# A change to a kernel

A Trainium2 kernel in raw Bass. Each change is traced through the code before it is run; then its result is given, and at the end why.

## The inputs

From the reference program:

~~~python
D_MODEL = 1024
BATCH = 1
SEQ = 256
DEPTH = 2
GRID_W = 64
NA_HEADS = 8
NA_HEAD_DIM = 64
NA_WIDTH = NA_HEADS * NA_HEAD_DIM
NA_WIN_R = 8
NA_WIN_C = 16
DA_HEADS = 4
DA_HEAD_DIM = 64
DA_V_DIM = 2 * DA_HEAD_DIM
DA_WIDTH = DA_HEADS * DA_V_DIM
MIX_WIDTH = NA_WIDTH + DA_WIDTH
IN_COLS = 4 * NA_WIDTH + 4 * DA_WIDTH
Q_BLOCK = 128
T5_BUCKETS = 32
T5_MAX_EXACT = 8
T5_MAX_DIST = 128
NORM_EPS = 1e-6
SUBLN_EPS = 1e-5
N_A_LAYERS = DEPTH // 2
N_B_LAYERS = DEPTH - N_A_LAYERS
POOL_WINDOWS = (2, 4, 8, 16)
N_POOL_GROUPS = len(POOL_WINDOWS)
POOL_GROUP = D_MODEL // N_POOL_GROUPS
HEAD_DIM = 128
N_HEADS = D_MODEL // HEAD_DIM
MOBA_BLOCK = 256
MOBA_TOPK = 3
Q_CHUNK = 64
D_FF = ((8 * D_MODEL // 3 + 255) // 256) * 256
ROPE_THETA = 10000.0
EPS = 1e-6
N_SUBLAYERS = 3
N_MOD = 3 * N_SUBLAYERS
MACARON_WEIGHT = 0.5
_drawn_inputs = setup_inputs
def setup_inputs(seed=0):
    out = dict(first_inputs(seed))
    for name, value in second_inputs(seed + 1).items():
        if name != "x":
            out[name + "_2"] = value
    return out
def setup_inputs(seed=0):
    import zlib
    import numpy as np
    out = dict(_drawn_inputs(seed))
    spreads = {}
    factors = {'norm_g': 5.13,
     'na_rpb': 4.675,
     'subln_g': 8.0,
     'final_g': 4.998,
     'kv_norm_2': 5.571,
     'k_norm_2': 8.0,
     'q_norm_2': 8.0}
    for name, (base, spread) in spreads.items():
        noise = np.random.default_rng([zlib.crc32(name.encode()), seed]).standard_normal(out[name].shape)
        drawn = base * np.exp(spread * noise) if base else spread * noise
        out[name] = __import__('jax').numpy.asarray(drawn.astype(out[name].dtype))
    for name, factor in factors.items():
        out[name] = (out[name] * factor).astype(out[name].dtype)
    return out
~~~

## The kernel

This version passes the check below. Parts that the changes do not touch are left out, as marked.

~~~python
import math
from contextlib import ExitStack
import numpy as np
import concourse.bass as bass
from concourse import mybir
ALU = mybir.AluOpType
ACT = mybir.ActivationFunctionType
AX = mybir.AxisListType
F32 = mybir.dt.float32
F32R = mybir.dt.float32r
P = 128
D = 1024
T = 256
NT = T // P
KC = D // P
DEPTH = 2
HEADS_NA, DH_NA = 8, 64
HEADS_DA, DV_DA = 4, 128
GRID_W, WIN_R, WIN_C = 64, 8, 16
# ... lines 20 to 25 left out
RAW, RING = 6, 4
BIASES = 2
EPS, SUB_EPS = 1e-6, 1e-5
NEG = -1e30
N_VEC = 20
# ... lines 31 to 40 stand in the diff
W_IN_ORDER = (2048, 2560, 3072, 0, 512, 1024, 3584, 1536)
IN_GROUPS = (("q", "b"), ("k", "b"), ("v", "b"), ("q", "a"), ("k", "a"), ("v", "a"), ("g", "b"), ("g", "a"))
class Signals:
# ... lines 44 to 46 left out
    def sem(self, kind):
        if kind not in self.sems:
            self.sems[kind] = self.ctx.enter_context(self.nc.semaphore(kind))
        return self.sems[kind]
    def inc(self, kind, *key):
        self.count[kind] = self.count.get(kind, 0) + 1
        assert (kind, key) not in self.seen, (kind, key)
        self.seen[kind, key] = self.count[kind]
        return self.sem(kind), 1
    def same(self, kind, key, other, other_key):
        self.seen[kind, key] = (other, self.seen[other, other_key])
    def at(self, kind, *key):
        assert not self.known or (kind, key) in self.known, (kind, key)
        value = self.known.get((kind, key), 1)
        if isinstance(value, tuple):
            kind, value = value
        return self.sem(kind), value
# ... lines 64 to 71 left out
    units, first = [], {}
    def column_groups(name, w, groups):
        first[name] = len(units)
# ... lines 75 to 79 left out
        first[name] = len(units)
# ... lines 81 to 84 left out
        column_groups(("up", layer, i), ffn_in[layer, i],
                      [((g * GC, (g + 1) * GC), (DFF + g * GC, DFF + (g + 1) * GC)) for g in range(NG)])
        row_pairs(("down", layer, i), ffn_out[layer, i])
    for layer in range(DEPTH):
# ... lines 89 to 105 left out
def fill_step(k):
    if k < 6:
        return {4: 4, 5: 6}[k]
    return 4 * ((k - 2) // 2) if k % 2 == 0 else 4 * ((k - 3) // 2) + 1
# ... lines 110 to 113 left out
def program(nc, known, x_in, w_in, w_out, ffn_in, ffn_out, pool_w, w_kv, w_q, w_o, ada_w, kv_ada_w,
            norm_cols, ada_b_cols, c_cols, na_bias, t5_bias, lam_rows, sub_cols, qk_rows,
            pool_cols, rope, causal, window_weights, identity, out):
    units, first = weight_units(w_in, w_out, ffn_in, ffn_out, pool_w, w_kv, w_q, w_o)
    NU = len(units)
    vec_src = ([(ada_w[0], i * D) for i in range(9)] + [(kv_ada_w, 0), (kv_ada_w, D)]
               + [(ada_w[1], i * D) for i in range(9)])
    HALF_SLOTS = KC // 2
    N_ADA = N_VEC * 2 * HALF_SLOTS
# ... lines 123 to 133 stand in the diff
        return ada_after[(2 * v + half) * HALF_SLOTS + HALF_SLOTS - 1]
    HALVES = [(v, half) for v in range(N_VEC) for half in range(2)]
    sum_step, sum_unit = {}, {}
    for v, half in HALVES:
# ... lines 138 to 144 stand in the diff
                e = first[b] + 1
        sum_unit[v, half] = e
    for h in range(2, len(HALVES)):
        if HALVES[h - 2] in sum_unit:
            assert sum_unit[HALVES[h - 2]] + 2 < half_end(*HALVES[h]), HALVES[h]
    vec_end = [sum_unit.get((v, 1), 0) + 4 for v in range(N_VEC)]
    with ExitStack() as ctx:
        S = Signals(ctx, nc, known.get("signals", {}))
        job_bank, acc_bank = Banks(known.get("jobs", {})), Banks(known.get("accs", {}))
# ... lines 154 to 162 left out
        hn = sb("hn", [P, NT, D])
# ... lines 164 to 166 left out
        ident = sb("ident", [P, P])
# ... lines 168 to 174 left out
        lamt = sb("lamt", [P, DEPTH, 8])
        stat = sb("stat", [P, 64])
# ... lines 177 to 185 left out
        with ExitStack() as one:
            qT = {b: sb(f"q{b}T", [P, 4, T], where=one) for b in "ab"}
            kT = {b: sb(f"k{b}T", [P, 4, T], where=one) for b in "ab"}
            vv = {b: sb(f"v{b}", [P, NT, 512], where=one) for b in "ab"}
            gg = {b: sb(f"g{b}", [P, NT, 512], where=one) for b in "ab"}
            lg1 = sb("lg1", [P, 2, NT, T], where=one)
            pr1 = sb("pr1", [P, 4, NT, T], where=one)
            pT1 = sb("pT1", [P, 2, NT, T], where=one)
            bias1 = sb("bias1", [P, BIASES, NT, T], where=one)
# ... lines 195 to 207 left out
        with ExitStack() as four:
# ... lines 209 to 211 left out
            lg2 = sb("lg2", [P, 3, 3 * P], where=four)
# ... lines 213 to 219 left out
        bias_in = [ctx.enter_context(nc.semaphore(f"bias_in{i}")) for i in range(BIASES)]
# ... lines 221 to 231 left out
        def bank(b, n=1):
            return ps[:, b:b + n, :].rearrange("p b c -> p (b c)")
        def st(i, n=1):
            return stat[:, i:i + n]
        NORMS = {"a0": (0, None), "a1": (1, None), "f00": (3, (0, 1)), "pool": (4, (3, 4)),
                 "f01": (5, (6, 7)), "kv": (9, (9, 10)), "f10": (6, (11, 12)), "moba": (7, (14, 15)),
                 "f11": (8, (17, 18))}
# ... lines 239 to 266 stand in the diff
        def half_of(name, half):
            if name in (("y", 0), ("y", 1)) and half == 1:
                return yn_hi[:], yn_lo[:]
# ... lines 270 to 278 left out
        def _(sp):
            sp.dma_start(x[:, 0, :], x_in[0:P, :]).then_inc(x_in_sem[0], 16)
            for u in range(NU):
# ... lines 282 to 284 left out
                into = raw[:, u % RAW, :].rearrange("p (k n) -> p k n", k=parts[0].shape[1])
                at = 0
                for part in parts:
                    n = part.shape[2]
                    sp.dma_start(into[:, :, at:at + n], part).then_inc(raw_in[u % RAW], 16)
# ... lines 290 to 295 left out
                for j in ada_at(u - 1):
                    if j >= ADA_RING:
                        sp.wait_ge(*S.at("ada_used", j - ADA_RING))
                    part, pair = divmod(j, HALF_SLOTS)
                    w, col = vec_src[part // 2]
                    col += 512 * (part % 2)
                    rows = w[2 * pair * P:(2 * pair + 2) * P, col:col + 512].rearrange("(k p) n -> p k n", p=P)
                    sp.dma_start(ada_raw[:, j % ADA_RING], rows).then_inc(ada_in[j % ADA_RING], 16)
# ... lines 304 to 310 left out
        heads_one = [(layer, kind, h) for layer in range(DEPTH)
                     for kind, n in (("da", HEADS_DA), ("na", HEADS_NA)) for h in range(n)]
        @block.gpsimd
        def _(pool):
            pool.memset(minus_half[:], -0.5).then_inc(*S.inc("minus_half_ready"))
            pool.wait_ge(*S.at("minus_half_ready"))
            def rsqrt(at, n, *key):
                pool.wait_ge(*S.at("mean_ready", *key))
                pool.tensor_tensor(st(at, n), st(at, n), minus_half[:, 0:n], ALU.pow).then_inc(
# ... lines 320 to 374 left out
        def _(act):
# ... lines 376 to 385 left out
            def norm_stat(name, t, squares=hn):
                act.wait_ge(*S.at("x_ready", name, t))
                act.activation(squares[:, t, :], x[:, t, :], ACT.Square, accum_out=st(t)).then_inc(
                    *S.inc("squares_ready", name, t))
            def norm_scale(name, t):
                act.wait_ge(*S.at("rsqrt_ready", name, t))
                act.wait_ge(*S.at("squares_ready", name, t))
                act.activation(hn[:, t, :], x[:, t, :], ACT.Copy, scale=st(t)).then_inc(
# ... lines 394 to 400 left out
            def stage_second(name, t, scale, shift, part, kind="xT_done"):
# ... lines 402 to 404 left out
                for k in (2 * part, 2 * part + 1):
                    kk = 4 + k
                    block_ = bank(b)[:, k * P:(k + 1) * P]
                    ins = act.activation(block_, block_, ACT.Identity, scale=scale[:, kk:kk + 1],
                                         bias=shift[:, kk:kk + 1] if shift is not None else 0.0)
# ... lines 410 to 419 left out
            def norm(name, last, front=norm_front):
                scale, shift = norm_cols_of(name)
# ... lines 422 to 430 left out
                stat, scaled = front(name, 1)
# ... lines 432 to 434 left out
                high_halves(name, 1, scale, shift)
            def copy_pT(into, b, width, *key):
                act.wait_ge(*S.at("pT_done", *key))
                act.activation(into, bank(b)[:, 0:width], ACT.Copy).then_inc(*S.inc("pT_ready", *key))
            def row_copy(name):
                for half in range(2):
                    b = job_bank["row", name, half]
                    act.wait_ge(*S.at("row_done", name, half))
# ... lines 443 to 454 stand in the diff
            for into, src in first_consts:
                act.dma_start(into, src).then_inc(first_in, 16)
            act.wait_ge(*S.at("minus_half_ready"))
# ... lines 458 to 466 stand in the diff
                        if i:
# ... lines 468 to 488 stand in the diff
                if layer == 0:
                    act.wait_ge(const_in, N_CONST)
                    act.activation(ccol[:, 1, :], ccol[:, 0, :], ACT.Tanh, scale=0.5).then_inc(*S.inc("c_tanh"))
                    act.wait_ge(*S.at("lambda_dots"))
                    act.activation(lamt[:, :, 2:4], lamt[:, :, 0:2], ACT.Exp).then_inc(*S.inc("lambda_exp"))
                    load_bias(0)
                    load_bias(1)
                for s in range(32):
                    for g in range(8):
                        if s == group_end(g):
                            what, kind = IN_GROUPS[g]
# ... lines 500 to 506 left out
                            elif what == "v":
                                act.activation(vv[kind][:], both, ACT.Copy).then_inc(*S.inc("v_ready", layer, kind))
                            else:
                                act.activation(gg[kind][:], both, ACT.Tanh, scale=0.5).then_inc(
# ... lines 511 to 521 left out
            def final_front(name, t):
                def stat():
                    final_stat(name, t)
                def scaled():
                    act.wait_ge(*S.at("final_scale_ready", t))
                    act.activation(hn[:, t, :], hn[:, t, :], ACT.Copy, scale=st(2 + t)).then_inc(
                        *S.inc("x_hat_ready", name, t))
                return stat, scaled
            def final_stat(name, t):
# ... lines 531 to 533 left out
                act.activation(squares_of_x, x[:, t, :], ACT.Square, accum_out=st(t)).then_inc(
                    *S.inc("squares_ready", "fin", t))
                act.wait_ge(*S.at("xg_ready", t))
                act.activation(squares_of_xg, hn[:, t, :], ACT.Square, accum_out=st(2 + t)).then_inc(
                    *S.inc("squares_ready", name, t))
            def copy_kT(s):
                if s in K_T:
                    g = K_T[s]
                    for pair in range(2):
                        act.wait_ge(*S.at("kT_done", g, pair))
# ... lines 544 to 612 left out
            for s in range(16):
# ... lines 614 to 617 left out
                for g in [g for g in range(4) if group_end(g) == s]:
                    act.wait_ge(*S.at("acc_done", "kv", g, 1))
                    b = acc_bank["kv", g]
                    into = (qk if g < 2 else kvv)[:, :, (g % 2) * 512:(g % 2) * 512 + 512]
                    act.activation(into, ps[:, b:b + 2, :], ACT.Copy).then_inc(*S.inc("kv_copied", g))
                    if g < 2:
                        act.wait_ge(*S.at("kv_copied", g))
                        for t in range(NT):
                            for h in range(4):
                                hh = slice(g * 512 + h * P, g * 512 + (h + 1) * P)
                                ins = act.activation(rot[:, t, hh], qk[:, t, hh], ACT.Square,
                                                     accum_out=st(48 + 8 * g + 4 * t + h))
# ... lines 630 to 643 left out
            for t in range(NT):
# ... lines 645 to 652 left out
                for h in range(NH):
                    ins = act.activation(hn[:, t, h * P:(h + 1) * P], qk[:, t, h * P:(h + 1) * P], ACT.Square,
                                         accum_out=st(48 + h))
                ins.then_inc(*S.inc("head_squares", "q", t))
            fill(o)
            def copy_q2T(quad):
                b = job_bank["q2T", 1, quad]
                act.wait_ge(*S.at("q2T_done", 1, quad))
                act.activation(q2T[:, 4 * quad:4 * quad + 4, P:T], bank(b).rearrange("p (h c) -> p h c", h=4),
                               ACT.Copy).then_inc(*S.inc("q2T_last", quad))
# ... lines 663 to 669 stand in the diff
            copy_q2T(0)
            fill(o + 2)
# ... lines 672 to 675 left out
            for h in range(NH):
                copy_pT(pT2[:, h % 3, :], job_bank["pT", "mb", h], 3 * P, "mb", h)
# ... lines 678 to 689 left out
        def _(dve):
            done, low_done = [0], [0]
            def link(ins):
                n = S.count.get("dve_chain", 0)
                ins.then_inc(*S.inc("dve_chain", n))
                dve.wait_ge(S.sem("dve_chain"), n + 1)
            def reduce_vector(v, half):
                dve.wait_ge(*S.at("ada_sumT_done", v, half))
                b = job_bank["ada", v, half]
                dve.tensor_reduce(mods[:, v, 4 * half:4 * half + 4], bank(b).rearrange("p (k c) -> p k c", k=4),
                                  AX.X, ALU.add).then_inc(*S.inc("ada_reduced", v, half))
# ... lines 701 to 761 left out
            def norm_mean(name, t):
                dve.wait_ge(*S.at("squares_ready", name, t))
                dve.tensor_scalar(st(t), st(t), 1.0 / D, EPS, ALU.mult, ALU.add).then_inc(
# ... lines 765 to 777 left out
            def low_part(name, t, half, kind="xT_done"):
                dve.wait_ge(*S.at("h_hi_ready", name, t, half))
                b = job_bank[kind, name, t, half]
                hi, lo = half_of(name, half)
# ... lines 782 to 785 left out
            def norm(name, last, update):
                scale, shift = norm_cols_of(name)
# ... lines 788 to 803 left out
            def add_update(src, name, gate):
                def update(t):
                    dve.wait_ge(*S.at("acc_done", src, t))
                    b = acc_bank[src, t]
                    if gate:
                        for half in range(2):
                            dve.wait_ge(*S.at("row_ready", gate, half))
                        link(dve.tensor_tensor(bank(b, 2), bank(b, 2), row[:], ALU.mult))
                    dve.tensor_tensor(x[:, t, :], bank(b, 2), x[:, t, :], ALU.add).then_inc(
                        *S.inc("x_ready", name, t))
                return update
            def loaded(t):
                dve.wait_ge(x_in_sem[t], 16)
                dve.tensor_scalar(st(61), st(61), 1.0, None, ALU.mult).then_inc(*S.inc("x_ready", "a0", t))
# ... lines 818 to 831 stand in the diff
                    link(dve.tensor_tensor(lamr[:, layer, 0:4:2, :], lamr[:, layer, 0:4:2, :],
                                           lamr[:, layer, 1:4:2, :], ALU.mult))
                for layer in range(DEPTH):
                    ins = dve.tensor_reduce(lamt[:, layer, 0:2], lamr[:, layer, 0:4:2, :], AX.X, ALU.add)
                ins.then_inc(*S.inc("lambda_dots"))
                for w in range(2):
                    for i, (trig_i, half) in enumerate(((0, 0), (1, 1), (0, 1), (1, 0))):
                        g = qk_norm[:, w, half * 64:half * 64 + 64].unsqueeze(1).broadcast_to([P, NT, 64])
# ... lines 840 to 846 left out
                for layer in range(DEPTH):
                    lam_init = 0.8 - 0.6 * math.exp(-0.3 * layer)
                    link(dve.tensor_tensor(lamt[:, layer, 4:5], lamt[:, layer, 3:4], lamt[:, layer, 2:3],
                                           ALU.subtract))
                    link(dve.tensor_scalar(lamt[:, layer, 4:5], lamt[:, layer, 4:5], -lam_init, None, ALU.add))
                    link(dve.tensor_scalar(subc[:, layer, 4:8], subc[:, layer, 4:8], 0.5 * (1.0 - lam_init), None,
                                           ALU.mult))
                    dve.tensor_scalar(subc[:, layer, 0:4], subc[:, layer, 0:4], 0.5, None, ALU.mult).then_inc(
# ... lines 855 to 885 stand in the diff
                        for m in range(2):
                            if h:
# ... lines 888 to 920 stand in the diff
                        dve.tensor_scalar(st(at, NT), st(at, NT), 1.0 / DV_DA, SUB_EPS, ALU.mult, ALU.add).then_inc(
                            *S.inc("mean_ready", "sub", layer, h))
                        dve.wait_ge(*S.at("rsqrt_ready", "sub", layer, h))
# ... lines 924 to 930 stand in the diff
            link(dve.memset(stat[:], 1.0))
            dve.wait_ge(first_in, N_FIRST)
            for layer in range(DEPTH):
# ... lines 934 to 937 left out
                for s in range(32):
                    for kind, half in (("b", 1), ("a", 0)):
                        if s == GATE_AT[kind]:
# ... lines 941 to 943 left out
                            dve.scalar_tensor_tensor(out=ga[:], in0=ga[:], scalar=1.0, in1=ps[:, b:b + 2, :],
                                                     op0=ALU.add, op1=ALU.mult).then_inc(
# ... lines 946 to 958 left out
            def final_update(t):
# ... lines 960 to 963 left out
                dve.tensor_tensor(hn[:, t, :], x[:, t, :], row[:], ALU.mult).then_inc(*S.inc("xg_ready", t))
# ... lines 965 to 970 left out
                dve.tensor_scalar(st(2 + t), st(2 + t), 1.0 / D, EPS, ALU.mult, ALU.add).then_inc(
                    *S.inc("mean_ready", "f00", t))
                dve.tensor_scalar(x[:, t, :], hn[:, t, :], st(t), None, ALU.mult).then_inc(*S.inc("x_ready", "f00", t))
                dve.wait_ge(*S.at("x_ready", "f00", t))
                dve.wait_ge(*S.at("rsqrt_ready", "f00", t))
                dve.tensor_scalar(st(2 + t), st(2 + t), st(t), None, ALU.mult).then_inc(
# ... lines 977 to 1056 left out
            def head_mean(at, n, *key):
                dve.wait_ge(*S.at("head_squares", *key))
                dve.tensor_scalar(st(at, n), st(at, n), 1.0 / DH, EPS, ALU.mult, ALU.add).then_inc(
# ... lines 1060 to 1089 left out
            for t in range(NT):
# ... lines 1091 to 1100 left out
                dve.tensor_scalar(q_scale[:, t, :], st(48, NH), DH ** -0.5, None, ALU.mult).then_inc(
                    *S.inc("rsqrt_used", "q", t))
                for quad in range(2 if t == 0 else 0):
                    dve.wait_ge(*S.at("q2T_done", t, quad))
                    b = job_bank["q2T", t, quad]
                    dve.tensor_copy(q2T[:, 4 * quad:4 * quad + 4, t * P:(t + 1) * P],
                                    bank(b).rearrange("p (h c) -> p h c", h=4)).then_inc(*S.inc("q2T_ready", t, quad))
            dve.wait_ge(*S.at("rsqrt_used", "q", 1))
            dve.wait_ge(mask_in, 16)
            def mb_logits(h):
# ... lines 1111 to 1117 stand in the diff
                                                   op0=ALU.mult, op1=ALU.add)
                link(ins)
                dve.tensor_reduce(st(rs + 2), lg[:, 0:P], AX.X, ALU.max, negate=True)
# ... lines 1121 to 1127 stand in the diff
                b = job_bank["out", "mb", h]
                for t in range(NT):
                    ins = dve.tensor_scalar(hn[:, t, h * P:(h + 1) * P], bank(b)[:, t * P:(t + 1) * P],
                                            st(rs + t), None, ALU.mult)
                ins.then_inc(*S.inc("y_ready", "mb", h))
# ... lines 1133 to 1153 left out
        def _(pe):
            jobs, uses = [], []
            def job(kind, key, freed):
                n = len(jobs)
                if n >= len(JOB_BANKS):
                    pe.wait_ge(*S.at(*jobs[n - len(JOB_BANKS)]))
                jobs.append(freed)
                b = JOB_BANKS[n % len(JOB_BANKS)]
                job_bank[(kind, *key)] = b
                return b
# ... lines 1164 to 1170 left out
            def half_step(u, t, nk, k_in_lhs, lhs, banks, start, stop, done=None):
                hi, lo = lhs
# ... lines 1173 to 1194 left out
            def ada_sum(v, half):
                pe.wait_ge(*S.at("ada_used", (2 * v + half) * HALF_SLOTS + HALF_SLOTS - 1))
# ... lines 1197 to 1273 left out
            def encoder_work(layer, s):
                for what, h in short_work(layer, s):
                    if what == "ada":
                        ada_sum(*h)
                    elif what == "qkT":
                        pe.wait_ge(*S.at("qk_staged", layer, h))
                        for pair in range(2):
                            b = job("qkT", (layer, h, pair), ("qkT_half" if pair == 0 else "qkT_ready", layer, h))
                            for c in range(2):
                                for t in range(NT):
                                    col = (2 * pair + c) * P
                                    ins = pe.transpose(bank(b)[:, c * T + t * P:c * T + (t + 1) * P],
# ... lines 1286 to 1331 stand in the diff
            pe.wait_ge(first_in, N_FIRST)
            for layer in range(DEPTH):
                name = f"a{layer}"
# ... lines 1335 to 1340 left out
                def freed(g):
                    what, kind = IN_GROUPS[g]
# ... lines 1343 to 1358 left out
            def keys_T(s):
                if s in K_T:
# ... lines 1361 to 1363 left out
                    for pair in range(2):
# ... lines 1365 to 1370 left out
                        ins.then_inc(*S.inc("kT_done", g, pair))
# ... lines 1372 to 1493 left out
    rows = T // GRID_W
# ... lines 1495 to 1518 left out
    def get(name):
        return np.ascontiguousarray(np.asarray(inputs[name]))
# ... lines 1521 to 1564 left out
~~~

## The check

Each version is built for the chip and then run in the instruction-level simulator with its race detector on. The run must end, and the outputs must be finite and agree with the reference within bounds. A version can fail by a data race, a semaphore race, a deadlock, NaN or inf, wrong values, a read of memory that it has not written, or a refusal by the build. The simulator fills memory that was never written with NaN and refuses most reads of bytes that still belong to an earlier tile.

## Change 1, to the kernel above

~~~diff
--- before.py
+++ after.py
@@ -31,10 +31,11 @@
 QUIET = (("pool", ("up", 0, 1)), ("kv", ("up", 1, 0)))
 ADA_RING = 4
 ACT_T = {8: 0, 10: 1, **{4 * g + 2: g - 1 for g in range(3, NG)}}
-K_MEAN, K_ROPE, K_T = {7: 0, 12: 1}, {8: (0, 0), 10: (0, 1), 13: (1, 0), 15: (1, 1)}, {12: 0, 19: 1}
+K_MEAN, K_ROPE, K_T = {7: 0, 12: 1}, {8: (0, 0), 10: (0, 1), 13: (1, 0), 15: (1, 1)}, {17: 0, 21: 1}
 POOL_IN = (0, 5, 7, 9, 10, 11, 12, 13, 14, 15)
 POOL_UP = (0, *range(5, 2 * NG, 2))
-POOL_KV = (0, 5, 7)
+POOL_KV = (0, 3)
+POOL_OUT = (0, 1)
 POOL_DOWN = (1, 3, 5, 7)
 JOB_BANKS = (4, 5, 6)
 ADA_BANK = 7
@@ -123,11 +124,13 @@
     load = np.full(first["q"] - 5, 1.0)
     load[:first["up", 0, 0]] = 0.0
     for layer in range(DEPTH):
-        load[first["in", layer] + 4:first["in", layer] + 16] = 1.6
+        load[first["in", layer] + 4:first["in", layer] + 16] = 1.25
     for a, b in QUIET:
         load[first[a] - 4:first[b] + 2] = 0.5 if a == "pool" else 0.3
     share = np.cumsum(load) / load.sum()
-    ada_after = [int(np.searchsorted(share, (j + 0.5) / N_ADA)) for j in range(N_ADA)]
+    n_early = N_ADA - 2 * HALF_SLOTS
+    ada_after = [int(np.searchsorted(share, (j + 0.5) / n_early)) for j in range(n_early)]
+    ada_after += [first["up", 1, 1] + 3 + 2 * j for j in range(2 * HALF_SLOTS)]
     def ada_at(u):
         return [j for j in range(N_ADA) if ada_after[j] == u]
     def half_end(v, half):
@@ -138,7 +141,7 @@
         e = half_end(v, half)
         if e < first["up", 0, 0]:
             layer = int(e >= first["in", 1])
-            sum_step.setdefault((layer, fill_step(e - first["in", layer]) + 1), []).append((v, half))
+            sum_step.setdefault((layer, fill_step(e - first["in", layer]) + 3), []).append((v, half))
             continue
         for a, b in (*QUIET, (("up", 0, 0), ("up", 0, 0))):
             if first[a] - 4 <= e < first[b] + 2:
@@ -239,28 +242,33 @@
         pool_units = set()
         for layer in range(DEPTH):
             pool_units |= {first["in", layer] + k for k in POOL_IN}
+            pool_units |= {first["out", layer] + k for k in POOL_OUT}
             for i in range(2):
                 pool_units |= {first["up", layer, i] + k for k in POOL_UP}
                 pool_units |= {first["down", layer, i] + k for k in POOL_DOWN}
         pool_units |= {first["kv"] + k for k in POOL_KV} | {first["q"], first["pool"]} | {first["o"] + k for k in range(4)}
         Q_K_T = {6: 0, 8: 1, 17: 3, 20: 4}
         DA_SCORES, DA_DIFF, DA_PT, DA_OUT = (10, 13, 16, 19), (12, 15, 18, 21), (14, 17, 20, 23), (15, 18, 21, 24)
-        NA_SCORES, NA_PT, NA_OUT = (*range(21, 28), 27), tuple(range(23, 31)), (*range(25, 32), 31)
+        NA_PAIRS = HEADS_NA // 2
+        NA_SCORES, NA_PT, NA_OUT = (21, 23, 25, 27), (24, 26, 28, 30), (25, 27, 29, 31)
         GATE_AT = {"b": group_end(6), "a": group_end(7)}
         YT_AT = {28: 0, 30: 1}
         def short_work(layer, s):
-            work = [("ada", half) for half in sum_step.get((layer, s), [])]
+            work = [("ada_reduce", half) for half in sum_step.get((layer, s - 1), [])]
             work += [("diff", h) for h in range(HEADS_DA) if DA_DIFF[h] == s]
-            work += [("na_out", h) for h in range(HEADS_NA) if NA_OUT[h] == s]
+            work += [("na_out", p) for p in range(NA_PAIRS) if NA_OUT[p] == s]
             work += [("da_out", h) for h in range(HEADS_DA) if DA_OUT[h] == s]
-            work += [("na_pT", h) for h in range(HEADS_NA) if NA_PT[h] == s]
+            work += [("na_pT", p) for p in range(NA_PAIRS) if NA_PT[p] == s]
             work += [("da_pT", h) for h in range(HEADS_DA) if DA_PT[h] == s]
             work += [("qkT", Q_K_T[s])] if s in Q_K_T else []
             work += [("yT", YT_AT[s])] if s in YT_AT else []
-            work += [("na_scores", h) for h in range(HEADS_NA) if NA_SCORES[h] == s]
+            work += [("na_scores", p) for p in range(NA_PAIRS) if NA_SCORES[p] == s]
             work += [("da_scores", h) for h in range(HEADS_DA) if DA_SCORES[h] == s]
+            work += [("ada", half) for half in sum_step.get((layer, s), [])]
             return work
         def na_stat(h):
+            return 4 + 4 * (h % 4)
+        def mb_stat(h):
             return 4 + 4 * (h % 5)
         def da_stat(h, m):
             return 20 + 4 * (2 * (h % 2) + m)
@@ -443,12 +451,13 @@
                     act.activation(row[:, half * 512:half * 512 + 512], bank(b), ACT.Copy).then_inc(
                         *S.inc("row_ready", name, half))
             def exps(s, w, rs, *key):
-                act.wait_ge(*S.at("row_max_ready", *key))
                 for t in range(NT):
-                    ins = act.activation(pr1[:, w, t, :], lg1[:, s, t, :], ACT.Exp, bias=st(rs + 2 + t),
+                    ins = act.activation(pr1[:, w, t, :], lg1[:, s, t, :], ACT.Exp, bias=st(rs + 2 + t), scale=-1.0,
                                          accum_out=st(rs + t))
                 ins.then_inc(*S.inc("exp_ready", *key))
             def load_bias(i):
+                if i >= len(heads_one):
+                    return
                 layer, kind, h = heads_one[i]
                 act.dma_start(bias1[:, i % BIASES], na_bias[layer, h] if kind == "na" else t5_bias[h]).then_inc(
                     bias_in[i % BIASES], 16)
@@ -458,9 +467,13 @@
             act.activation(row[:, 0:1], minus_half[:, 0:1], ACT.Exp).then_inc(*S.inc("tables_loaded"))
             def encoder_work(layer, s):
                 for what, i in short_work(layer, s):
-                    if what in ("na_pT", "da_pT"):
-                        key = (what[:2], layer, i)
+                    if what == "da_pT":
+                        key = ("da", layer, i)
                         copy_pT(pT1[:, i % 2].rearrange("p k q -> p (k q)"), job_bank[("pT", *key)], 512, *key)
+                    elif what == "na_pT":
+                        for h in (2 * i, 2 * i + 1):
+                            key = ("na", layer, h)
+                            copy_pT(pT1[:, h % 2].rearrange("p k q -> p (k q)"), job_bank[("pT", *key)], 512, *key)
                     elif what == "da_out":
                         act.wait_ge(*S.at("out_done", "da", layer, i))
                         b = job_bank["out", "da", layer, i]
@@ -468,21 +481,23 @@
                             act.wait_ge(*S.at("sub_squares", layer, i - 1))
                         for t in range(NT):
                             ins = act.activation(row[:, t * P:(t + 1) * P], bank(b)[:, t * P:(t + 1) * P], ACT.Square,
-                                                 accum_out=st(44 + NT * (i % 2) + t))
+                                                 scale=st(da_stat(i, 0) + t), accum_out=st(44 + NT * (i % 2) + t))
                         ins.then_inc(*S.inc("sub_squares", layer, i))
                     elif what == "yT":
                         for part in range(2):
                             stage_second(("y", layer), i, subc[:, layer, :], None, part, "yT_done")
                         high_part(("y", layer), i, 1, "yT_done")
-                    elif what in ("na_scores", "da_scores"):
-                        n = heads_one.index((layer, what[:2], i))
-                        if what == "na_scores":
-                            exps(i % 2, i % 4, na_stat(i), "na", layer, i)
-                        else:
-                            for m in range(2):
-                                exps(m, 2 * (i % 2) + m, da_stat(i, m), "da", layer, i, m)
-                        if n + BIASES < len(heads_one):
-                            load_bias(n + BIASES)
+                    elif what == "na_scores":
+                        for h in (2 * i, 2 * i + 1):
+                            act.wait_ge(*S.at("row_max_ready", "na", layer, h))
+                            load_bias(heads_one.index((layer, "na", h)) + BIASES)
+                            exps(h % 2, h % 4, na_stat(h), "na", layer, h)
+                    elif what == "da_scores":
+                        for m in range(2):
+                            act.wait_ge(*S.at("row_max_ready", "da", layer, i, m))
+                            if m:
+                                load_bias(heads_one.index((layer, "da", i)) + BIASES)
+                            exps(m, 2 * (i % 2) + m, da_stat(i, m), "da", layer, i, m)
             for layer in range(DEPTH):
                 u0 = first["in", layer]
                 norm(f"a{layer}", u0 - 1)
@@ -663,7 +678,7 @@
                 S.same("q2T_ready", (1, quad), "q2T_last", (quad,))
             def mb_exp(h):
                 act.wait_ge(*S.at("row_max_ready", "mb", h))
-                rs = na_stat(h)
+                rs = mb_stat(h)
                 act.activation(pr2[:, h % 3, 0:P], lg2[:, h % 3, 0:P], ACT.Exp, bias=st(rs + 2), accum_out=st(rs))
                 act.activation(pr2[:, h % 3, P:3 * P], lg2[:, h % 3, P:3 * P], ACT.Exp, bias=st(rs + 3),
                                accum_out=st(rs + 1)).then_inc(*S.inc("exp_ready", "mb", h))
@@ -818,14 +833,14 @@
                 dve.wait_ge(*S.at("x_ready", "a0", t))
             def bias_wait(i):
                 dve.wait_ge(bias_in[i % BIASES], 16 * (i // BIASES + 1))
-            def logits(s, rs, scale, i, *key):
+            def logits(s, rs, i, *key):
                 b = job_bank[("scores", *key)]
                 dve.wait_ge(*S.at("scores_done", *key))
-                link(dve.scalar_tensor_tensor(out=lg1[:, s].rearrange("p t k -> p (t k)"), in0=bank(b), scalar=scale,
-                                              in1=bias1[:, i % BIASES].rearrange("p t k -> p (t k)"), op0=ALU.mult,
-                                              op1=ALU.add))
-                dve.tensor_reduce(st(rs + 2, 2), lg1[:, s], AX.X, ALU.max, negate=True).then_inc(
-                    *S.inc("row_max_ready", *key))
+                for t in range(NT):
+                    ins = dve.tensor_tensor_reduce(lg1[:, s, t, :], bank(b)[:, t * T:(t + 1) * T],
+                                                   bias1[:, i % BIASES, t, :], -1.0, 3.0e38, ALU.add, ALU.min,
+                                                   st(rs + 2 + t))
+                ins.then_inc(*S.inc("row_max_ready", *key))
             def constants():
                 dve.wait_ge(const_in, N_CONST)
                 for layer in range(DEPTH):
@@ -855,31 +870,33 @@
                         *S.inc("sub_cols_ready", layer))
                     dve.wait_ge(*S.at("sub_cols_ready", layer))
             def gate_heads(layer, kind, half):
-                kind_of, n = {"a": ("na", HEADS_NA), "b": ("da", HEADS_DA)}[kind]
+                kind_of, n = {"a": ("na", NA_PAIRS), "b": ("da", HEADS_DA)}[kind]
                 dve.wait_ge(*S.at("y_ready", kind_of, layer, n - 1))
                 dve.wait_ge(*S.at("gate_ready", layer, kind))
                 y = hn[:, :, half * 512:half * 512 + 512]
                 dve.tensor_tensor(y, y, gg[kind][:], ALU.mult).then_inc(*S.inc("y_gated", layer, kind))
             def encoder_work(layer, s):
                 for what, h in short_work(layer, s):
-                    if what == "ada":
+                    if what == "ada_reduce":
                         reduce_vector(*h)
                     elif what == "qkT":
-                        into = {"q": qT, "k": kT}[IN_GROUPS[h][0]][IN_GROUPS[h][1]]
+                        q_or_k, kind = IN_GROUPS[h]
+                        into = (qT if q_or_k == "q" else kT)[kind]
                         for pair in range(2):
                             dve.wait_ge(*S.at("qkT_done", layer, h, pair))
                             b = job_bank["qkT", layer, h, pair]
-                            dve.tensor_copy(into[:, 2 * pair:2 * pair + 2, :].rearrange("p k c -> p (k c)"),
-                                            bank(b)).then_inc(
+                            dve.tensor_scalar(into[:, 2 * pair:2 * pair + 2, :].rearrange("p k c -> p (k c)"), bank(b),
+                                              DH_NA ** -0.5 if q_or_k == "q" else 1.0, None, ALU.mult).then_inc(
                                 *S.inc("qkT_half" if pair == 0 else "qkT_ready", layer, h))
                     elif what == "na_scores":
-                        n = heads_one.index((layer, "na", h))
-                        bias_wait(n)
-                        if h >= 2:
-                            dve.wait_ge(*S.at("exp_ready", "na", layer, h - 2))
-                        else:
-                            dve.wait_ge(*S.at("exp_ready", "da", layer, HEADS_DA - 1, h))
-                        logits(h % 2, na_stat(h), DH_NA ** -0.5, n, "na", layer, h)
+                        for head in (2 * h, 2 * h + 1):
+                            n = heads_one.index((layer, "na", head))
+                            bias_wait(n)
+                            if h:
+                                dve.wait_ge(*S.at("exp_ready", "na", layer, head - 2))
+                            else:
+                                dve.wait_ge(*S.at("exp_ready", "da", layer, HEADS_DA - 1, head))
+                            logits(head % 2, na_stat(head), n, "na", layer, head)
                     elif what == "da_scores":
                         n = heads_one.index((layer, "da", h))
                         bias_wait(n)
@@ -888,33 +905,30 @@
                                 dve.wait_ge(*S.at("exp_ready", "da", layer, h - 1, m))
                             elif layer:
                                 dve.wait_ge(*S.at("exp_ready", "na", layer - 1, HEADS_NA - 2 + m))
-                            logits(m, da_stat(h, m), DH_NA ** -0.5, n, "da", layer, h, m)
+                            logits(m, da_stat(h, m), n, "da", layer, h, m)
                     elif what == "diff":
                         w = 2 * (h % 2)
-                        for m in range(2):
-                            rs = da_stat(h, m)
-                            dve.wait_ge(*S.at("exp_ready", "da", layer, h, m))
-                            link(dve.reciprocal(st(rs, 2), st(rs, 2)))
                         r0, r1 = da_stat(h, 0), da_stat(h, 1)
-                        link(dve.tensor_scalar(st(r1, 2), st(r1, 2), lamt[:, layer, 4:5], None, ALU.mult))
+                        dve.wait_ge(*S.at("exp_ready", "da", layer, h, 0))
+                        dve.wait_ge(*S.at("exp_ready", "da", layer, h, 1))
+                        link(dve.reciprocal(st(r1, 2), st(r1, 2)))
+                        link(dve.scalar_tensor_tensor(out=st(r1, 2), in0=st(r1, 2), scalar=lamt[:, layer, 4:5],
+                                                      in1=st(r0, 2), op0=ALU.mult, op1=ALU.mult))
                         for t in range(NT):
-                            ins = dve.tensor_scalar(pr1[:, w, t, :], pr1[:, w, t, :], st(r0 + t), None, ALU.mult)
-                        link(ins)
-                        for t in range(NT):
-                            ins = dve.scalar_tensor_tensor(out=pr1[:, w, t, :], in0=pr1[:, w + 1, t, :],
-                                                           scalar=st(r1 + t), in1=pr1[:, w, t, :],
-                                                           op0=ALU.mult, op1=ALU.add)
-                        ins.then_inc(*S.inc("diff_ready", layer, h))
+                            dve.scalar_tensor_tensor(out=pr1[:, w, t, :], in0=pr1[:, w + 1, t, :],
+                                                     scalar=st(r1 + t), in1=pr1[:, w, t, :],
+                                                     op0=ALU.mult, op1=ALU.add)
+                        dve.reciprocal(st(r0, 2), st(r0, 2)).then_inc(*S.inc("diff_ready", layer, h))
                     elif what == "na_out":
-                        rs = na_stat(h)
-                        dve.wait_ge(*S.at("exp_ready", "na", layer, h))
-                        link(dve.reciprocal(st(rs, 2), st(rs, 2)))
+                        r = stat[:, na_stat(2 * h):na_stat(2 * h) + 8].rearrange("p (j c) -> p c j", c=4)[:, 0:NT, :]
+                        dve.wait_ge(*S.at("exp_ready", "na", layer, 2 * h + 1))
+                        link(dve.reciprocal(r, r))
                         dve.wait_ge(*S.at("out_done", "na", layer, h))
                         b = job_bank["out", "na", layer, h]
-                        for t in range(NT):
-                            ins = dve.tensor_scalar(hn[:, t, h * DH_NA:(h + 1) * DH_NA],
-                                                    bank(b)[:, t * P:t * P + DH_NA], st(rs + t), None, ALU.mult)
-                        ins.then_inc(*S.inc("y_ready", "na", layer, h))
+                        pair = hn[:, :, h * 2 * DH_NA:(h + 1) * 2 * DH_NA].rearrange("p t (j d) -> p t j d", j=2)
+                        dve.tensor_tensor(pair, bank(b)[:, 0:NT * P].rearrange("p (t j d) -> p t j d", t=NT, j=2),
+                                          r.unsqueeze(3).broadcast_to([P, NT, 2, DH_NA]), ALU.mult).then_inc(
+                            *S.inc("y_ready", "na", layer, h))
                     elif what == "da_out":
                         at = 44 + NT * (h % 2)
                         dve.wait_ge(*S.at("sub_squares", layer, h))
@@ -924,7 +938,8 @@
                         b = job_bank["out", "da", layer, h]
                         for t in range(NT):
                             ins = dve.tensor_scalar(hn[:, t, 512 + h * P:512 + (h + 1) * P],
-                                                    bank(b)[:, t * P:(t + 1) * P], st(at + t), None, ALU.mult)
+                                                    bank(b)[:, t * P:(t + 1) * P], st(at + t),
+                                                    st(da_stat(h, 0) + t), ALU.mult, ALU.mult)
                         ins.then_inc(*S.inc("y_ready", "da", layer, h))
                     elif what == "yT":
                         low_part(("y", layer), h, 1, "yT_done")
@@ -1111,7 +1126,7 @@
                 if h >= 3:
                     dve.wait_ge(*S.at("exp_ready", "mb", h - 3))
                 dve.wait_ge(*S.at("scores_done", "mb", h))
-                b, lg, rs = job_bank["scores", "mb", h], lg2[:, h % 3, :], na_stat(h)
+                b, lg, rs = job_bank["scores", "mb", h], lg2[:, h % 3, :], mb_stat(h)
                 for t, cols_ in enumerate((slice(0, P), slice(P, 3 * P))):
                     ins = dve.scalar_tensor_tensor(out=lg[:, cols_], in0=bank(b)[:, cols_],
                                                    scalar=q_scale[:, t, h:h + 1], in1=mask[:, cols_],
@@ -1121,7 +1136,7 @@
                 dve.tensor_reduce(st(rs + 3), lg[:, P:3 * P], AX.X, ALU.max, negate=True).then_inc(
                     *S.inc("row_max_ready", "mb", h))
             def mb_out(h):
-                rs = na_stat(h)
+                rs = mb_stat(h)
                 dve.wait_ge(*S.at("exp_ready", "mb", h))
                 link(dve.reciprocal(st(rs, 2), st(rs, 2)))
                 dve.wait_ge(*S.at("out_done", "mb", h))
@@ -1286,46 +1301,56 @@
                                                        qk_stage[:, t, col:col + P], ident[:])
                             ins.then_inc(*S.inc("qkT_done", layer, h, pair))
                     elif what in ("na_scores", "da_scores"):
-                        a = what[:1] if what[:1] == "n" else "d"
-                        for m in range(1 if a == "n" else 2):
-                            if a == "n":
-                                if h == 0:
-                                    pe.wait_ge(*S.at("qkT_ready", layer, 4))
-                                key, q_, k_, lo, chunk = ("na", layer, h), qT["a"], kT["a"], DH_NA * (h % 2), h // 2
+                        kind = "a" if what == "na_scores" else "b"
+                        if h == 0:
+                            pe.wait_ge(*S.at("qkT_ready", layer, 4 if kind == "a" else 1))
+                        keys = [("na", layer, 2 * h + j) if kind == "a" else ("da", layer, h, j) for j in range(2)]
+                        b = [job("scores", key, ("row_max_ready", *key)) for key in keys]
+                        for t in range(NT):
+                            for j in range(2):
+                                rows = slice(j * DH_NA, (j + 1) * DH_NA)
+                                ins = pe.matmul(bank(b[j])[:, t * T:(t + 1) * T],
+                                                qT[kind][rows, h, t * P:(t + 1) * P], kT[kind][rows, h, :],
+                                                start=True, stop=True)
+                                if t == NT - 1:
+                                    ins.then_inc(*S.inc("scores_done", *keys[j]))
+                    elif what in ("na_pT", "da_pT"):
+                        for i in range(2 if what == "na_pT" else 1):
+                            if what == "na_pT":
+                                key, w = ("na", layer, 2 * h + i), (2 * h + i) % 4
+                                pe.wait_ge(*S.at("exp_ready", *key))
                             else:
-                                if h == 0:
-                                    pe.wait_ge(*S.at("qkT_ready", layer, 1))
-                                key, q_, k_, lo, chunk = ("da", layer, h, m), qT["b"], kT["b"], DH_NA * m, h
-                            b = job("scores", key, ("row_max_ready", *key))
-                            rows = slice(lo, lo + DH_NA)
+                                key, w = ("da", layer, h), 2 * (h % 2)
+                                pe.wait_ge(*S.at("diff_ready", layer, h))
+                            b = job("pT", key, ("pT_ready", *key))
                             for t in range(NT):
-                                ins = pe.matmul(bank(b)[:, t * T:(t + 1) * T], q_[rows, chunk, t * P:(t + 1) * P],
-                                                k_[rows, chunk, :], start=True, stop=True)
-                            ins.then_inc(*S.inc("scores_done", *key))
-                    elif what in ("na_pT", "da_pT"):
-                        key = (what[:2], layer, h)
-                        if what == "na_pT":
-                            pe.wait_ge(*S.at("exp_ready", *key))
-                            w = h % 4
-                        else:
-                            pe.wait_ge(*S.at("diff_ready", layer, h))
-                            w = 2 * (h % 2)
-                        b = job("pT", key, ("pT_ready", *key))
-                        for t in range(NT):
-                            for c in range(NT):
-                                ins = pe.transpose(bank(b)[:, c * T + t * P:c * T + (t + 1) * P],
-                                                   pr1[:, w, t, c * P:(c + 1) * P], ident[:])
-                        ins.then_inc(*S.inc("pT_done", *key))
-                    elif what in ("na_out", "da_out"):
-                        key = (what[:2], layer, h)
-                        v, n = (vv["a"], DH_NA) if what == "na_out" else (vv["b"], DV_DA)
-                        pe.wait_ge(*S.at("v_ready", layer, "a" if what == "na_out" else "b"))
+                                for c in range(NT):
+                                    ins = pe.transpose(bank(b)[:, c * T + t * P:c * T + (t + 1) * P],
+                                                       pr1[:, w, t, c * P:(c + 1) * P], ident[:])
+                            ins.then_inc(*S.inc("pT_done", *key))
+                    elif what == "na_out":
+                        pe.wait_ge(*S.at("v_ready", layer, "a"))
+                        b = job("out", ("na", layer, h), ("y_ready", "na", layer, h))
+                        for j in range(2):
+                            head = 2 * h + j
+                            pe.wait_ge(*S.at("pT_ready", "na", layer, head))
+                            for t in range(NT):
+                                at = t * P + j * DH_NA
+                                for c in range(NT):
+                                    ins = pe.matmul(bank(b)[:, at:at + DH_NA], pT1[:, j, c, t * P:(t + 1) * P],
+                                                    vv["a"][:, c, head * DH_NA:(head + 1) * DH_NA], start=(c == 0),
+                                                    stop=(c == NT - 1))
+                        ins.then_inc(*S.inc("out_done", "na", layer, h))
+                    elif what == "da_out":
+                        key = ("da", layer, h)
+                        pe.wait_ge(*S.at("v_ready", layer, "b"))
                         pe.wait_ge(*S.at("pT_ready", *key))
                         b = job("out", key, ("y_ready", *key))
                         for t in range(NT):
                             for c in range(NT):
-                                ins = pe.matmul(bank(b)[:, t * P:t * P + n], pT1[:, h % 2, c, t * P:(t + 1) * P],
-                                                v[:, c, h * n:(h + 1) * n], start=(c == 0), stop=(c == NT - 1))
+                                ins = pe.matmul(bank(b)[:, t * P:(t + 1) * P], pT1[:, h % 2, c, t * P:(t + 1) * P],
+                                                vv["b"][:, c, h * DV_DA:(h + 1) * DV_DA], start=(c == 0),
+                                                stop=(c == NT - 1))
                         ins.then_inc(*S.inc("out_done", *key))
                     elif what == "yT":
                         transpose_half(("y", layer), h, 1, "yT_done", [("y_gated", layer, "b")])
~~~

### Trace

1. Hunks in order.
- Constants: `K_T` becomes `{17: 0, 21: 1}`, `POOL_KV` becomes `(0, 3)`, `POOL_OUT` is new.
- `ada_after`: load 1.25; the last 8 slots are pinned after `first["up", 1, 1]`.
- `sum_step` moves from +1 to +3.
- `short_work`: NA runs in pairs, `ada` goes last, `ada_reduce` comes one step later. `na_stat` uses mod 4; `mb_stat` keeps the old formula.
- ACT: `exps` gets `scale=-1.0` and its wait moves to the callers; `load_bias` gets a guard; `na_pT` copies two heads; the `da_out` Square gets a pointer scale.
- DVE: `logits` becomes `tensor_tensor_reduce`; q is scaled at the `qkT` copy; `diff`, `na_out` and `da_out` change.
- PE: two score jobs are taken together with interleaved row halves; `na_pT` takes two jobs; `na_out` puts two heads in one bank.

2. Late ada slots. There are N_VEC*2*HALF_SLOTS = 160 slots, of which 152 are early. The late ones are vector 19, at up(1,1)+3, +5 … +17; its halves end at +9 and +17. D_FF is 2816, and `POOL_UP` runs to 2*NG. Vector 19 is the last of `ada_w[1]`, while `f11` takes columns `(17, 18)`, so 19 is not needed before that norm. The printed assertion `sum_unit[HALVES[h - 2]] + 2 < half_end(...)` compares (18,0) with +9 and holds. The consumers of `vec_end` are left out.

3. Can a summed half miss its reduction? Before `up` (0,0) only units in+4 to in+15 carry load. `fill_step(15)` = 4*6+1 = 25, so the sum is at 28 and the reduction at 29, inside `range(32)`. The earliest, k=4, gives 7 and 8. Each `ada` has an `ada_reduce` in the same layer. On DVE the reduction is first in its step, so no later item of that step stands in front of it. PE's banks wait only on the job three back.

4. `K_T` at 17 and 21 falls after the 16-step kv loop, where 19 already fell. The q and fill loops are left out. Both sides select with `if s in K_T`, so PE and ACT move together. `POOL_OUT` relies on a key `("out", layer)`; the unit list that defines it is left out.

5. Score matmuls. `b = [job(...) for key in keys]` takes two banks before any matmul. Could the second job wait on the first? Job n+1 waits for job n-2, so no. Trip order is b0 t0, b1 t0, b0 t1, b1 t1, with rows 0:64 and 64:128. The Trainium skill's PSUM page warns that different row tiles must not write one bank together; here each row half has its own bank. Each matmul has `start=True, stop=True`, so bits cleared by the second column block hurt nothing. The increment for j=0 sits on its last matmul, and PE matmuls complete in program order.

6. The job ring from step 24 in layer 1, by hand: da_out3, pT0, pT1 | out0, sc4, sc5 | pT2, pT3 | out1, sc6, sc7. sc4 waits for pT0's copy, which ACT makes in step 24. pT2 waits for `y_ready` of pair 0, and DVE runs `na_out` before `na_scores` in step 25. pT3 waits for `row_max_ready` of head 4, whose scores were already issued. No cycle appears.

7. Logits. `tensor_tensor_reduce(..., -1.0, 3.0e38, ALU.add, ALU.min, ...)`, read as scale, initial value, op0, op1, stores -(qk+bias), and its minimum is -max. `exps` then gives exp(-lg - max), which is exp(logit - max). A mask of -1e30 becomes 1e30, below 3.0e38. The 1/8 moved to the q copy: `DH_NA ** -0.5 if q_or_k == "q" else 1.0`, for both kinds. One input is in PSUM and one in SBUF, and the reduction is along the free axis. The Trainium skill does not give this builder's argument order; this remains the chief uncertainty.

8. Bias slots. ACT waits for `row_max_ready` of the head before `load_bias(n + 2)`; for DA it does so only when `m` is 1, after both readers. DVE is then finished with slot n%2. At the end of layer 1 the guard returns. `bias_in` counts 16 per load, with the prior load consumed first, so each value has one meaning.

9. Are `lg1` and `pr1` overwritten early? Head 4 waits for `exp_ready` of head 2, and ACT's order covers head 0; heads 0 and 1 wait for DA 3, m=0 and 1. `pr1` at step 21, slots 0 and 1: ACT copied DA 2's transpose in step 20, so PE had read slot 0, after DVE's `diff` had read slot 1. Step 23, slots 2 and 3: `da_pT` precedes `na_scores` in the list. Step 25: pair 0 was copied in step 24. Step 27: pair 1 in step 26. `pT1` at step 24: PE runs da_out(3) before na_pT(0), so `pT_done` covers the reads of slot 1.

10. Stat columns. Pair p uses bases 4, 8 or 12, 16; `r` picks base+4j+t, which is exactly st(rs+t). Pair 2 reuses pair 0's columns at step 25, after `na_out` of pair 0 in DVE order. DA uses 20 to 35. Column 20 now lives until `da_out` of h=0 at step 15; DA 2 starts at 16, and ACT's write waits for DVE's `row_max_ready`. h=1 ends at 18 and h=3 starts at 19. No overlap.

11. `diff`. r1 becomes (1/s1)*(-lam)*s0, linked before use. pr1 becomes p0 + r1*p1, and then s0 is inverted. The increment is on the reciprocal, while the two pr1 writes before it carry none. Could PE read early? ScalarE and VectorE queues are strict FIFO, and by the Trainium skill's VectorE page the next op does not start until the pipe empties, at least where held. The reciprocal is in the same quadrant, so overlap is conceivable on paper; however FIFO execution finishes the earlier writes before the later completion, and that completion is what PE waits on. The reciprocal touches r0, which the linked op has finished reading.

12. `da_out`. The Square with `scale=st(da_stat(i, 0) + t)` gives (out/s0)^2; ACT's read follows `out_done`, which follows `diff_ready` through PE. DVE multiplies by the rsqrt and 1/s0, two fp32 pointer scalars. The values agree with the old normalisation.

13. `na_out`. Four groups at columns t*128+j*64; each finishes c=0,1 before the next `start`, so bit clearing does no harm. The DVE product has free dims (t, j, d) = 2×2×64 on all three operands; the three-dimensional tensor_tensor layout holds them. `r` is linked, and `exp_ready` of head 2h+1 covers head 2h. The `y_ready` key is per pair, and `gate_heads` waits for `NA_PAIRS - 1` = 3.

14. Weighing. No data race, wait cycle or stale read was found in the printed lines. The riskiest new access is `tensor_tensor_reduce` writing `lg1` and the negated maximum; its hazards close with `ins.then_inc(*S.inc("row_max_ready", *key))`, and its values close if the scale applies to the sum. Second come the schedule constants, whose consumers are partly left out. The forecast is a pass, with H or F as the remainder.

Verdict before the run: it passes the check (chance of passing: 77 in 100).

### Result

The version passed the check. It also gave the right result on a Trainium2 chip.

## Why change 1 passed

A near version failed with a data race:

~~~text
RaceCondition: Single-core race (core 0)
WRITE(stat) without proper synchronization with prior op WRITE(stat) which is DVE instruction #1031, but this WRITE is only synchronized with DVE instructions through #1030.
Prior Instruction I-5017 : DVE Reciprocal wait:S[exp_ready]>=33 out=[dt.float32@stat_set+4:[[64, 128], [1, 2]]] in=[dt.float32@stat_set+4:[[64, 128], [1, 2]]]  update:S[dve_chain]++1
Current Instruction I-2590 : ACT Activation wait:S[row_max_ready]>=37 out=[dt.float32@pr2_set+384:[[1152, 128], [1, 128]], dt.float32@stat_set+4:[[64, 128], [1, 1]]] in=[dt.float32@lg2_set+384:[[1152, 128], [1, 128]], dt.float32@stat_set+6:[[64, 128], [1, 1]], 1, 0] func=ActivationFunctionType.Exp 
~~~

From that version to this one:

~~~diff
--- before.py
+++ after.py
@@ -269,4 +269,6 @@
         def na_stat(h):
             return 4 + 4 * (h % 4)
+        def mb_stat(h):
+            return 4 + 4 * (h % 5)
         def da_stat(h, m):
             return 20 + 4 * (2 * (h % 2) + m)
@@ -677,5 +679,5 @@
             def mb_exp(h):
                 act.wait_ge(*S.at("row_max_ready", "mb", h))
-                rs = na_stat(h)
+                rs = mb_stat(h)
                 act.activation(pr2[:, h % 3, 0:P], lg2[:, h % 3, 0:P], ACT.Exp, bias=st(rs + 2), accum_out=st(rs))
                 act.activation(pr2[:, h % 3, P:3 * P], lg2[:, h % 3, P:3 * P], ACT.Exp, bias=st(rs + 3),
@@ -1125,5 +1127,5 @@
                     dve.wait_ge(*S.at("exp_ready", "mb", h - 3))
                 dve.wait_ge(*S.at("scores_done", "mb", h))
-                b, lg, rs = job_bank["scores", "mb", h], lg2[:, h % 3, :], na_stat(h)
+                b, lg, rs = job_bank["scores", "mb", h], lg2[:, h % 3, :], mb_stat(h)
                 for t, cols_ in enumerate((slice(0, P), slice(P, 3 * P))):
                     ins = dve.scalar_tensor_tensor(out=lg[:, cols_], in0=bank(b)[:, cols_],
@@ -1135,5 +1137,5 @@
                     *S.inc("row_max_ready", "mb", h))
             def mb_out(h):
-                rs = na_stat(h)
+                rs = mb_stat(h)
                 dve.wait_ge(*S.at("exp_ready", "mb", h))
                 link(dve.reciprocal(st(rs, 2), st(rs, 2)))
~~~

The place most easily broken is the statistics columns shared with the MOBA heads. `na_out` views columns `na_stat(2 * h)` to +8 as one pair, so `na_stat` had to leave modulo 5 and became `4 + 4 * (h % 4)`; under modulo 5, heads 4 and 5 would sit at 20 and 4.

The near version also used that modulo 4 for MOBA, so head 4 received head 0's columns 4 to 7. Its message fits exactly. `exp_ready>=33` is MOBA head 0 after 2 × 16 encoder increments. `row_max_ready>=37` is head 4. `pr2_set+384` is slot 4 % 3 = 1. ACT's `accum_out` writes column 4, ordered only through DVE #1030, while head 0's reciprocal on columns 4 and 5 is #1031. So head 4's maxima precede `mb_out(0)` on DVE. The message supplies the deciding rule: a wait on an engine's increment covers its instructions only through the one that increments.

`return 4 + 4 * (h % 5)` in `mb_stat`, used in `mb_exp`, `mb_logits` and `mb_out`, puts head 4 at 20. Head 5 reuses column 4; the loop that orders `mb_logits(5)` against `mb_out(0)` is left out, but the race detector passed the run, so head 5's write of column 4 is ordered after head 0's use. This is the formula the passing kernel had as `na_stat`.

The encoder tolerates modulo 4 because `short_work` lists `na_out` before `na_scores`, so pair 0 is finished before pair 2's maxima in step 25.

The trace in hindsight. The forecast was right. 

Step 10 gave the sound reason for the encoder columns. MOBA was never traced: step 1 says only "`mb_stat` keeps the old formula", and no step asks how many MOBA heads are live at once, which is the risk the near version exposed. Step 14 named `tensor_tensor_reduce` instead.

Step 4 rests on left-out consumers. Step 2's "holds" rests on an uncomputed `sum_unit`; the build settles it. Step 11's completion claim goes beyond the skill page on VectorE, which says the DRAIN is no data-visibility fence; the message's "through #1030" shows the checker does count in DVE order. The result settles step 7's argument order and step 13's operand shape.

To carry over. When a modulus for shared statistics columns is reduced for one user, check every other user of the same function, and count how many heads it has live before the first one's last read or write.
